# A change to a kernel

A Trainium2 kernel in Tile for eight cores. Each change is traced through the code before it is run; then its result is given, and at the end why.

## The inputs

From the reference program:

~~~python
D_MODEL = 1024
BATCH = 1
SEQ = 2048
DEPTH = 1
HEAD_DIM = 64
D_MIX = D_MODEL
D_RWKV = D_MIX // 2
D_FOX = D_MIX - D_RWKV
H_RWKV = D_RWKV // HEAD_DIM
H_FOX = D_FOX // HEAD_DIM
DECAY_LORA = 64
AAA_LORA = 64
Q_BLOCK = 128
NORM_EPS = 1e-6
GN_EPS = 64e-5
RW_COLS = 3 * D_RWKV + DECAY_LORA + AAA_LORA
FOX_COLS = 3 * D_FOX + H_FOX
GATE_COLS = D_MIX
D_IN_PROJ = RW_COLS + FOX_COLS + GATE_COLS
kernel_name = "hymba_rwkv7_fox_hybrid"
_first_inputs = setup_float32
_narrow_inputs = setup_float32
~~~

The reference program's inputs, by name, type and shape, before any split over the cores:

~~~text
x: bfloat16 [1, 2048, 1024]
norm_g: bfloat16 [1, 1024]
w_in: bfloat16 [1, 1024, 4232]
rw_mu: bfloat16 [1, 1664]
rw_w_up: bfloat16 [1, 64, 512]
rw_w0: bfloat16 [1, 512]
rw_a_up: bfloat16 [1, 64, 512]
rw_a0: bfloat16 [1, 512]
rw_k_k: bfloat16 [1, 512]
rw_k_a: bfloat16 [1, 512]
rw_r_k: bfloat16 [1, 8, 64]
rw_gn_g: bfloat16 [1, 512]
rw_gn_b: bfloat16 [1, 512]
fox_q_g: bfloat16 [1, 64]
fox_k_g: bfloat16 [1, 64]
fox_b_f: bfloat16 [1, 8]
w_out: bfloat16 [1, 1024, 1024]
final_g: bfloat16 [1024]
~~~

## The kernel

This version passes the check below.

~~~python
import math
from itertools import zip_longest
import numpy as np
import ml_dtypes
import concourse.bass as bass
import concourse.tile as tile
from concourse import mybir
F32 = mybir.dt.float32
BF = mybir.dt.bfloat16
ACT = mybir.ActivationFunctionType
ALU = mybir.AluOpType
AX = mybir.AxisListType
GROUPS = [list(range(8))]
NEG = -1.0e30
def input_shard_spec():
    every = ("core_a", "core_b", "hbm")
    spec = {nm: (None, every) for nm in ("rw_w0", "rw_a0", "rw_k_k", "rw_k_a", "rw_gn_g", "rw_gn_b")}
    spec["rw_r_k"] = (None, every, None)
    spec["rw_w_up"] = (None, None, every)
    spec["rw_a_up"] = (None, None, every)
    return spec
def _constants():
    i = np.arange(128)
    eye = np.eye(128)
    same = (i[:, None] // 64) == (i[None, :] // 64)
    s = (i % 64)[:, None]
    t = np.arange(64)[None, :]
    cols = {}
    cols["ident"] = eye
    cols["mq"] = np.where(i[None, :] > i[:, None], NEG, 0.0)
    cols["mk"] = np.where(i[None, :] < i[:, None], NEG, 0.0)
    cols["ones"] = same * 1.0
    cols["center"] = eye - same / 64.0
    strict = (s < t) * 1.0
    incl = (s <= t) * 1.0
    cols["m4"] = np.concatenate([strict, incl, strict, incl], 1)
    cols["eye2"] = (t == s) * 1.0
    def level(row, col, l):
        return ((row >> (l + 1)) == (col >> (l + 1))) & (((row >> l) & 1) == 1) & (((col >> l) & 1) == 0)
    cols["l0"] = level(s, t, 0) * 1.0
    for l in range(6):
        cols["lt%d" % l] = level(t, s, l) * 1.0
    where, at, parts = {}, 0, []
    for k, v in cols.items():
        where[k] = (at, v.shape[1])
        at += v.shape[1]
        parts.append(v)
    return np.concatenate(parts, 1).astype(np.float32), where
def kernel(tc, ins, outs):
    nc = tc.nc
    out = outs[0]
    x = ins["x"]
    w_in = ins["w_in"]
    const_np, where = _constants()
    ncol = const_np.shape[1]
    ctab = nc.inline_tensor(const_np.astype(ml_dtypes.bfloat16), name="ctab")
    ftab_np = np.zeros((128, 144), np.float32)
    ftab_np[0:8, 0:8] = np.triu(np.ones((8, 8)), 1)
    ftab_np[0:8, 8:16] = 1.0
    i128 = np.arange(128)
    ftab_np[:, 16:144] = (i128[:, None] % 64) == (i128[None, :] % 64)
    ftab = nc.inline_tensor(ftab_np, name="ftab")
    from contextlib import ExitStack
    with ExitStack() as es:
        cp = es.enter_context(tc.sbuf_pool(name="cp", bufs=1))
        wk = es.enter_context(tc.sbuf_pool(name="wk", bufs=2))
        pa = es.enter_context(tc.psum_pool(name="pa", bufs=4))
        psc = es.enter_context(tc.psum_pool(name="psc", bufs=3))
        po = es.enter_context(tc.psum_pool(name="po", bufs=1))
        hpb = es.enter_context(tc.sbuf_pool(name="hpb", bufs=1))
        mid = tc.sbuf_pool(name="mid", bufs=1)
        mp_ = mid.__enter__()
        def T2(name):
            return mp_.tile([128, 1024], BF, name=name)
        early = tc.sbuf_pool(name="early", bufs=1)
        ep_ = early.__enter__()
        def PA(shape=(128, 512), dt=F32):
            return pa.tile(list(shape), dt, name="pa_t", tag="pa")
        pid = nc.partition_id()
        idn = cp.tile([128, 128], BF, name="idn")
        consts = cp.tile([128, ncol - 128], BF, name="consts")
        def C(k):
            a, n = where[k]
            return idn[:] if k == "ident" else consts[:, a - 128:a - 128 + n]
        xa = ep_.tile([128, 2, 1024], BF, name="xa")
        def load_x(eng, j, q):
            eng.dma_start(out=xa[q * 64:q * 64 + 64, j, :], in_=x[0, bass.ds(pid * 64 + (q * 2 + j) * 512, 64), :])
        ngr = cp.tile([8, 128], BF, name="ngr")
        rows = cp.tile([12, 64], BF, name="rows")
        wl = ep_.tile([128, 8, 136], BF, name="wl")
        wv = w_in[0].rearrange("(k p) c -> p k c", p=128)
        wt = cp.tile([128, 8, 512], BF, name="wt")
        nc.scalar.preload_act_table_set("exp_and_others")
        nc.scalar.dma_start(out=idn[:], in_=ctab[:, 0:128])
        nc.sync.dma_start(out=ngr[:], in_=ins["norm_g"][0, :].rearrange("(k p) -> k p", p=128))
        load_x(nc.sync, 0, 0)
        load_x(nc.scalar, 0, 1)
        nc.sync.dma_start(out=wl[:, :, 0:128], in_=wv[:, :, 1536:1664])
        load_x(nc.scalar, 1, 0)
        load_x(nc.sync, 1, 1)
        nc.scalar.dma_start(out=wl[:, :, 128:136], in_=wv[:, :, 3200:3208])
        bfv = cp.tile([8, 1], BF, name="bfv")
        nc.sync.dma_start(out=rows[0:3, :], in_=ins["rw_mu"][0, 0:1536].rearrange("(i c) -> i c", i=3)[:, bass.ds(pid * 64, 64)])
        nc.scalar.dma_start(out=rows[3:5, :], in_=ins["rw_mu"][0, 1536:1664].rearrange("(i c) -> i c", i=2))
        nc.scalar.dma_start(out=bfv[:], in_=ins["fox_b_f"][0, :].rearrange("(p o) -> p o", o=1))
        for n, nm in enumerate(("rw_k_k", "rw_k_a", "rw_r_k", "rw_w0", "rw_a0", "fox_q_g", "fox_k_g")):
            src = ins[nm][0, :, :] if nm == "rw_r_k" else ins[nm][0:1, :]
            (nc.sync if n % 2 else nc.scalar).dma_start(out=rows[5 + n:6 + n, :], in_=src)
        offs = [0, 512, 1024, 2688, 3208, 3720, 1664, 2176]
        def load_w(eng, s):
            eng.dma_start(out=wt[:, :, s * 64:s * 64 + 64], in_=wv[:, :, bass.ds(pid * 64 + offs[s], 64)])
        load_w(nc.sync, 1)
        load_w(nc.sync, 0)
        load_w(nc.sync, 2)
        nc.scalar.dma_start(out=consts[:], in_=ctab[:, 128:])
        load_w(nc.sync, 6)
        load_w(nc.sync, 7)
        load_w(nc.sync, 3)
        ft = cp.tile([128, 144], F32, name="ft")
        nc.sync.dma_start(out=ft[:], in_=ftab[:])
        load_w(nc.sync, 4)
        load_w(nc.sync, 5)
        wup = cp.tile([128, 64], BF, name="wup")
        nc.sync.dma_start(out=wup[0:64, :], in_=ins["rw_w_up"][0])
        nc.sync.dma_start(out=wup[64:128, :], in_=ins["rw_a_up"][0])
        gnr = cp.tile([128, 2, 64], BF, name="gnr")
        nc.sync.dma_start(out=gnr[:, 0, :], in_=ins["rw_gn_g"][0, :].partition_broadcast(128))
        nc.sync.dma_start(out=gnr[:, 1, :], in_=ins["rw_gn_b"][0, :].partition_broadcast(128))
        eps6 = cp.tile([128, 4], F32, name="eps6")
        nc.vector.memset(eps6[:, 0:1], 1e-6)
        nc.vector.memset(eps6[:, 1:2], 64e-5)
        nc.vector.memset(eps6[:, 2:3], -0.5)
        nc.vector.memset(eps6[:, 3:4], 10.0 * math.log(2.0))
        qa = cp.tile([128, 2048], BF, name="qa")
        ka = cp.tile([128, 2048], BF, name="ka")
        pv = PA((128, 8), BF)
        nc.tensor.transpose(pv[:], ngr[:], C("ident")[0:8, 0:8])
        ng = cp.tile([128, 8], F32, name="ng")
        nc.vector.tensor_copy(ng[:], pv[:])
        ss = cp.tile([128, 2], F32, name="ss")
        xs = ep_.tile([128, 2, 1024], BF, name="xs")
        rs = cp.tile([128, 2], F32, name="rs")
        rt = cp.tile([128, 2], F32, name="rt")
        own = [ep_.tile([128, 9, 128], BF, name="own%d" % b) for b in range(2)]
        f_own = ep_.tile([8, 2, 2, 64], F32, name="f_own")
        hp = [hpb.tile([128, 8, 9, 128], BF, name="hp%d" % b, tag="hp%d" % b) for b in range(2)]
        f_all = cp.tile([8, 256], F32, name="f_all")
        bf32 = cp.tile([8, 1], F32, name="bf32")
        nc.vector.tensor_copy(bf32[:], bfv[:])
        for j in range(2):
            sq = wk.tile([128, 1024], BF, name="sq", tag="sq", bufs=1)
            nc.scalar.activation(sq[:], xa[:, j, :], ACT.Square, accum_out=ss[:, j:j + 1])
            nc.vector.tensor_scalar(rt[:, j:j + 1], ss[:, j:j + 1], 1.0 / 1024, 1e-6, ALU.mult, ALU.add)
            nc.gpsimd.tensor_tensor(rs[:, j:j + 1], rt[:, j:j + 1], eps6[:, 2:3], ALU.pow)
            nc.vector.tensor_scalar_mul(xs[:, j, :], xa[:, j, :], rs[:, j:j + 1])
            for k0 in (0, 4):
                pt = PA((128, 4, 128), BF)
                for k in range(4):
                    nc.tensor.transpose(pt[:, k, :], xs[:, j, (k0 + k) * 128:(k0 + k + 1) * 128], C("ident"))
                nc.vector.tensor_tensor(own[j][:, k0:k0 + 4, :], pt[:], ng[:, k0:k0 + 4].unsqueeze(2).to_broadcast([128, 4, 128]), ALU.mult)
            pl = PA((128, 128))
            for k in range(8):
                nc.tensor.matmul(pl[:], wl[:, k, 0:128], own[j][:, k, :], start=(k == 0), stop=(k == 7))
            nc.scalar.copy(own[j][:, 8, :], pl[:])
            pf = PA((8, 128))
            for k in range(8):
                nc.tensor.matmul(pf[:], wl[:, k, 128:136], own[j][:, k, :], start=(k == 0), stop=(k == 7))
            nc.vector.tensor_scalar_add(f_own[:, :, j, :], pf[:].rearrange("p (q t) -> p q t", q=2), bf32[:])
        with tc.collective(replica_groups=GROUPS, shared_outs=[h[:] for h in hp] + [f_all[:]], sems=3) as cc:
            def send(b):
                cc.remote_dma_broadcast_einops(
                    hp[b][:].rearrange("p r k t -> p r (k t)"), own[b][:].rearrange("p k t -> p (k t)"),
                    remote_sem=cc.sems[b], repeat="R p c -> S p R c")
            send(0)
            inc = cc.remote_dma_broadcast_einops(f_all[:], f_own[:].rearrange("p q j t -> p (q j t)"), remote_sem=cc.sems[2], rearrange="R S c -> S R c")
            send(1)
            cc.wait_inc(cc.sems[0], 16, acquire=[hp[0][:]])
            cc.wait_inc(cc.sems[2], inc, acquire=[f_all[:]])
            cc.wait_inc(cc.sems[1], 16, acquire=[hp[1][:]])
        pv = PA((128, 12))
        for h in range(2):
            nc.tensor.matmul(pv[h * 64:h * 64 + 64, :], rows[0:12, :], C("ident")[0:12, 0:12], start=True, stop=True)
        vec = cp.tile([128, 9], F32, name="vec")
        nc.vector.tensor_copy(vec[:, 0:3], pv[:, 0:3])
        nc.vector.tensor_copy(vec[0:64, 3:4], pv[0:64, 3:4])
        nc.vector.tensor_copy(vec[64:128, 3:4], pv[64:128, 4:5])
        nc.vector.tensor_copy(vec[:, 4:9], pv[:, 5:10])
        V = lambda i: vec[:, i:i + 1]
        omu = cp.tile([128, 4], F32, name="omu")
        nc.vector.tensor_scalar(omu[:], vec[:, 0:4], -1.0, 1.0, ALU.mult, ALU.add)
        hv = cp.tile([128, 9], F32, name="hv")
        nc.vector.tensor_scalar_mul(hv[:], vec[:], 0.5)
        oka = cp.tile([128, 1], F32, name="oka")
        nc.vector.tensor_scalar(oka[:], V(5), -0.5, 1.0, ALU.mult, ALU.add)
        gq = cp.tile([128, 1], F32, name="gq")
        nc.vector.tensor_copy(gq[64:128], pv[64:128, 11:12])
        nc.vector.tensor_scalar_mul(gq[0:64], pv[0:64, 10:11], 0.125)
        nc.vector.memset(qa[64:70, :], 1.0)
        nc.vector.memset(ka[64:70, :], 1.0)
        raw = {}
        for nm in ("r", "k", "v"):
            raw[nm] = ep_.tile([128, 1028], BF, name="raw_" + nm)
            nc.vector.memset(raw[nm][0:64, 1:2], 0.0)
        raw["l"] = ep_.tile([128, 2052], BF, name="raw_l")
        nc.vector.memset(raw["l"][:, 1:2], 0.0)
        mix = {nm: cp.tile([128, 1024], BF, name="mix_" + nm) for nm in ("r", "k", "v")}
        mix["l"] = L = ep_.tile([128, 2048], BF, name="mix_l")
        vfs = cp.tile([128, 1024], BF, name="vfs")
        def proj2(s, j):
            p = PA()
            for k in range(8):
                for h in range(2):
                    nc.tensor.matmul(p[h * 64:h * 64 + 64, :], wt[:, k, s * 64:s * 64 + 64], hp[j][:, :, k, h * 64:h * 64 + 64], start=(k == 0), stop=(k == 7))
            return p
        def projqk(b):
            p = PA()
            q = b // 2
            for k in range(8):
                nc.tensor.matmul(p[:], wt[:, k, 384:512], hp[b % 2][:, :, k, q * 64:q * 64 + 64], start=(k == 0), stop=(k == 7))
            s2 = wk.tile([128, 512], BF, name="s2", tag="b2")
            nc.scalar.activation(s2[:], p[:], ACT.Square)
            return p, s2
        def qknorm(b):
            p, s2 = qk[b]
            pn = PA()
            nc.tensor.matmul(pn[:], C("ones"), s2[:], start=True, stop=True)
            ms = wk.tile([128, 512], F32, name="ms", tag="f4", bufs=4)
            nc.scalar.activation(ms[:], pn[:], ACT.Ln, scale=1.0 / 64, bias=eps6[:, 0:1])
            rn = wk.tile([128, 512], F32, name="rn", tag="f4", bufs=4)
            nc.scalar.activation(rn[:], ms[:], ACT.Exp, scale=-0.5)
            bs = slice(b * 512, (b + 1) * 512)
            nc.vector.scalar_tensor_tensor(qa[0:64, bs], p[0:64, :], gq[0:64], rn[0:64, :], ALU.mult, ALU.mult)
            nc.vector.scalar_tensor_tensor(ka[0:64, bs], p[64:128, :], gq[64:128], rn[64:128, :], ALU.mult, ALU.mult)
        def projraw(nm, s, j):
            p = proj2(s, j)
            nc.scalar.copy(raw[nm][:, 2 + j * 512:2 + (j + 1) * 512], p[:])
            nc.vector.tensor_scalar_mul(mix[nm][:, j * 512:(j + 1) * 512], raw[nm][:, 2 + j * 512:2 + (j + 1) * 512], omu[:, s:s + 1])
        def lraw(j):
            for q in (0, 1):
                nc.vector.tensor_copy(
                    raw["l"][:, 2 + (q * 2 + j) * 512:2 + (q * 2 + j + 1) * 512].rearrange("p (r t) -> p r t", t=64),
                    hp[j][:, :, 8, q * 64:q * 64 + 64])
        def projv(j):
            p = proj2(3, j)
            nc.scalar.copy(vfs[:, j * 512:(j + 1) * 512], p[:])
        def domix(nm, idx):
            rw_ = raw[nm]
            nc.vector.tensor_copy(rw_[64:128, 1:2], rw_[0:64, 1025:1026])
            nc.vector.scalar_tensor_tensor(mix[nm][:], rw_[:, 1:1025], V(idx), mix[nm][:], ALU.mult, ALU.add)
        PEA = {mybir.EngineType.PE, mybir.EngineType.Activation}
        man = tc.manual_schedule(engines=PEA)
        man.__enter__()
        nc.scalar.preload_act_table_set("natural_log_exp_and_others")
        thw = mp_.tile([128, 16, 66], F32, name="thw")
        nc.vector.memset(thw[:, :, 0:2], 0.0)
        rst = mp_.tile([128, 16, 66], BF, name="rst")
        nc.vector.memset(rst[:], 1.0)
        nc.vector.memset(rst[:, :, 0:2], 0.0)
        tha = T2("tha")
        fa = ep_.tile([8, 256], F32, name="fa")
        fb = ep_.tile([8, 256], F32, name="fb")
        fc = ep_.tile([8, 4, 64], F32, name="fc")
        one8 = ep_.tile([8, 4, 64], F32, name="one8")
        nc.vector.memset(one8[:], 1.0)
        nc.vector.memset(one8[:, :, 0:1], 0.0)
        nc.scalar.activation(fa[:], f_all[:], ACT.Abs)
        nc.scalar.activation(fa[:], fa[:], ACT.Exp, scale=-1.0)
        nc.scalar.activation(fa[:], fa[:], ACT.Ln, bias=1.0)
        nc.vector.tensor_scalar_min(fb[:], f_all[:], 0.0)
        nc.vector.tensor_sub(fb[:], fa[:], fb[:])
        nc.vector.tensor_tensor_scan(fc[:].rearrange("p b t -> p (b t)"), one8[:].rearrange("p b t -> p (b t)"), fb[:], 0.0, ALU.mult, ALU.add)
        cex = cp.tile([8, 8], F32, name="cex")
        nc.vector.memset(cex[:], 0.0)
        nc.vector.tensor_copy(cex[:, 4:8], fc[:, :, 63])
        for b in range(3):
            nc.vector.tensor_add(cex[:, b + 1:b + 2], cex[:, b:b + 1], cex[:, 4 + b:5 + b])
        projraw("k", 1, 0)
        projraw("r", 0, 0)
        lraw(0)
        projraw("v", 2, 0)
        qk = {}
        qk[0] = projqk(0)
        projv(0)
        pc = PA((8, 4))
        nc.tensor.matmul(pc[:], ft[0:8, 0:8], cex[:, 4:8], start=True, stop=False)
        nc.tensor.matmul(pc[:], ft[0:8, 8:16], cex[:, 0:4], start=False, stop=True)
        off = cp.tile([8, 4], F32, name="off")
        nc.vector.tensor_copy(off[:], pc[:])
        dd = ep_.tile([8, 4, 64], F32, name="dd")
        nc.vector.tensor_add(dd[:], fc[:], off[:].unsqueeze(2).to_broadcast([8, 4, 64]))
        dp = ep_.tile([8, 3, 256], BF, name="dp")
        ddf = dd[:].rearrange("p b t -> p (b t)")
        for i in range(3):
            nc.vector.tensor_copy(dp[:, i, :], ddf)
            if i < 2:
                nc.vector.tensor_sub(ddf, ddf, dp[:, i, :])
        for i in range(3):
            for b in range(4):
                last = nc.sync.dma_start(
                    out=ka[64 + i:65 + i, b * 512:(b + 1) * 512].rearrange("o (r t) -> o r t", t=64),
                    in_=dp[:, i, b * 64:(b + 1) * 64])
        qknorm(0)
        projraw("k", 1, 1)
        lraw(1)
        for c in range(2):
            cs_ = slice(c * 1024, c * 1024 + 1024)
            nc.vector.tensor_scalar_mul(L[:, cs_], raw["l"][:, 2 + c * 1024:2 + (c + 1) * 1024], omu[:, 3:4])
            nc.vector.scalar_tensor_tensor(L[:, cs_], raw["l"][:, 1 + c * 1024:1 + (c + 1) * 1024], V(3), L[:, cs_], ALU.mult, ALU.add)
        projraw("r", 0, 1)
        nc.scalar.activation(L[0:64, :], L[0:64, :], ACT.Tanh)
        def wa(b):
            pw = PA()
            for h in range(2):
                nc.tensor.matmul(pw[h * 64:h * 64 + 64, :], wup[0:64, :], L[0:64, (b + 2 * h) * 512:(b + 2 * h + 1) * 512], start=True, stop=True)
            thb = wk.tile([128, 512], F32, name="thb", tag="f4", bufs=4)
            nc.scalar.activation(thb[:], pw[:], ACT.Tanh, scale=0.5, bias=hv[:, 7:8])
            nc.vector.tensor_scalar_add(thw[:, b * 8:b * 8 + 8, 2:66], thb[:].rearrange("p (c t) -> p c t", t=64), 1.0)
            pw2 = PA()
            for h in range(2):
                nc.tensor.matmul(pw2[h * 64:h * 64 + 64, :], wup[64:128, :], L[64:128, (b + 2 * h) * 512:(b + 2 * h + 1) * 512], start=True, stop=True)
            nc.scalar.activation(tha[:, b * 512:(b + 1) * 512], pw2[:], ACT.Tanh, scale=0.5, bias=hv[:, 8:9])
        domix("k", 1)
        domix("r", 0)
        projraw("v", 2, 1)
        qk[2] = projqk(2)
        wa(0)
        wa(1)
        cs = mp_.tile([128, 16, 66], F32, name="cs")
        nc.vector.tensor_tensor_scan(
            cs[:].rearrange("p c t -> p (c t)"), rst[:].rearrange("p c t -> p (c t)"), thw[:].rearrange("p c t -> p (c t)"), 0.0, ALU.mult, ALU.add)
        lam = 0.5 * math.exp(-0.5)
        ep = mp_.tile([128, 16, 66], BF, name="ep")
        em = mp_.tile([128, 16, 64], BF, name="em")
        nc.scalar.activation(ep[:], cs[:], ACT.Exp, scale=-lam)
        nc.scalar.activation(em[:], cs[:, :, 2:66], ACT.Exp, scale=lam)
        kkr = T2("kkr")
        nc.vector.tensor_scalar_mul(kkr[:], mix["k"][:], V(4))
        k2 = T2("k2")
        nc.vector.tensor_mul(k2[:], kkr[:], kkr[:])
        kk = T2("kk")
        def kknorm(b):
            bs = slice(b * 512, (b + 1) * 512)
            pn = PA()
            nc.tensor.matmul(pn[:], C("ones"), k2[:, bs], start=True, stop=True)
            km = wk.tile([128, 512], F32, name="km", tag="f4", bufs=4)
            nc.vector.tensor_scalar_max(km[:], pn[:], 1e-24)
            nc.scalar.activation(km[:], km[:], ACT.Ln, scale=float(2 ** 20))
            kn = wk.tile([128, 512], F32, name="kn", tag="f4", bufs=4)
            nc.scalar.activation(kn[:], km[:], ACT.Exp, scale=-0.5, bias=eps6[:, 3:4])
            nc.vector.tensor_mul(kk[:, bs], kkr[:, bs], kn[:])
        domix("v", 2)
        projv(1)
        nc.scalar.preload_act_table_set("natural_log_exp_and_others")
        qknorm(2)
        qk[1] = projqk(1)
        kknorm(0)
        kknorm(1)
        qk[3] = projqk(3)
        qknorm(1)
        qknorm(3)
        man.__exit__(None, None, None)
        early.__exit__(None, None, None)
        ar = cp.tile([128, 16, 2, 64], BF, name="ar")
        nb = cp.tile([128, 16, 64], BF, name="nb")
        kt = cp.tile([128, 16, 64], BF, name="kt")
        rkp = cp.tile([128, 1024], BF, name="rkp")
        rp = cp.tile([128, 16, 64], BF, name="rp")
        ect = cp.tile([128, 16], F32, name="ect")
        na = T2("na")
        nc.vector.tensor_scalar(na[:], tha[:], -0.5, -0.5, ALU.mult, ALU.add)
        kf = T2("kf")
        nc.vector.tensor_scalar(kf[:], tha[:], hv[:, 5:6], oka[:], ALU.mult, ALU.add)
        kp = T2("kp")
        nc.vector.tensor_mul(kp[:], mix["k"][:], kf[:])
        nb0 = T2("nb0")
        nc.vector.tensor_mul(nb0[:], kk[:], na[:])
        c3 = lambda a: a[:].rearrange("p (c t) -> p c t", t=64)
        art = mp_.tile([128, 16, 64], BF, name="art")
        nc.vector.tensor_mul(art[:], c3(kk), ep[:, :, 1:65])
        nc.scalar.copy(ar[:, :, 0, :], art[:])
        nc.vector.tensor_mul(ar[:, :, 1, :], c3(mix["r"]), ep[:, :, 2:66])
        nc.vector.tensor_mul(nb[:], c3(nb0), em[:])
        nc.vector.tensor_mul(kt[:], c3(kp), em[:])
        for h in range(2):
            for par in range(2):
                nc.scalar.copy(rp[par * 64:par * 64 + 64, h * 8:h * 8 + 8, :], ar[h * 64:h * 64 + 64, par::2, 1, :])
                q = 1 - par
                nc.vector.tensor_copy(ect[q * 64:q * 64 + 64, h * 8:h * 8 + 8], ep[h * 64:h * 64 + 64, par::2, 65])
        rk0 = T2("rk0")
        nc.gpsimd.tensor_mul(rk0[:], mix["r"][:], kp[:])
        nc.gpsimd.tensor_scalar(rkp[:], rk0[:], V(6), None, ALU.mult)
        rh = cp.tile([128, 16, 2, 64], BF, name="rh")
        nbt = cp.tile([128, 16, 64], BF, name="nbt")
        ktt = cp.tile([128, 16, 64], BF, name="ktt")
        vt = cp.tile([128, 16, 64], BF, name="vt")
        vb = cp.tile([128, 16, 64], BF, name="vb")
        va = cp.tile([128, 16, 65], BF, name="va")
        nc.vector.memset(va[:, :, 64:65], 2.0)
        half = lambda d: d.rearrange("p (h m) c -> p m h c", h=2)
        def tok(src, dst, eng):
            p = PA((128, 8, 128), BF)
            for m in range(8):
                nc.tensor.transpose(p[:, m, :], src(m), C("ident"))
            eng(half(dst), p[:].rearrange("p m (h c) -> p m h c", h=2))
        flat = lambda a: (lambda m: a[:, 2 * m:2 * m + 2, :].rearrange("p c t -> p (c t)"))
        plain = lambda a: (lambda m: a[:, m * 128:(m + 1) * 128])
        tok(plain(vfs), va[:, :, 0:64], nc.scalar.copy)
        tok(flat(art), rh[:, :, 0, :], nc.vector.tensor_copy)
        tok(flat(nb), nbt[:], nc.vector.tensor_copy)
        tok(flat(kt), ktt[:], nc.scalar.copy)
        for m0 in (0, 4):
            p = PA((128, 4, 128))
            for m in range(4):
                nc.tensor.matmul(p[:, m, :], plain(mix["v"])(m0 + m), C("center"), start=True, stop=True)
            nc.scalar.copy(half(vt[:])[:, m0:m0 + 4], p[:].rearrange("p m (h c) -> p m h c", h=2))
        mid.__exit__(None, None, None)
        lp = es.enter_context(tc.sbuf_pool(name="late", bufs=1, reuse_waits="tile"))
        am = lp.tile([128, 16, 4, 64], BF, name="am")
        wu = lp.tile([128, 16, 2, 64], BF, name="wu")
        rpr = lp.tile([128, 16, 64], BF, name="rpr")
        pt_ = lp.tile([128, 16, 2, 64], BF, name="pt_")
        nc.gpsimd.memset(pt_[:], 0.0)
        qq = lp.tile([128, 16, 64], F32, name="qq")
        H = lp.tile([128, 17, 64], BF, name="H")
        nc.vector.memset(H[:, 0, :], 0.0)
        yt = lp.tile([128, 16, 128], BF, name="yt")
        sgt = lp.tile([128, 16, 128], BF, name="sgt")
        G1 = lp.tile([128, 16, 64], BF, name="G1")
        B1 = lp.tile([128, 16, 64], BF, name="B1")
        bon = lp.tile([128, 16], F32, name="bon")
        def chunks(T):
            h, m = T // 8, T % 8
            for par in range(2):
                yield h, m, par, 2 * m + par, slice(h * 64, h * 64 + 64), slice(par * 64, par * 64 + 64)
        m4 = C("m4").rearrange("p (g t) -> p g t", t=64)
        b8 = lambda k: C(k).unsqueeze(1).to_broadcast([128, 8, 64])
        def group(g):
            gs = slice(g * 8, g * 8 + 8)
            for T0 in range(g * 8, g * 8 + 8, 2):
                p = PA((128, 2, 4, 64))
                for i in range(2):
                    for h, m, par, c, hsl, psl in chunks(T0 + i):
                        nc.tensor.matmul(p[psl, i, 0:2, :], nb[hsl, c, :], ar[hsl, c, :, :], start=True, stop=True)
                        nc.tensor.matmul(p[psl, i, 2:4, :], kt[hsl, c, :], ar[hsl, c, :, :], start=True, stop=True)
                nc.vector.tensor_tensor(am[:, T0:T0 + 2], p[:], m4.unsqueeze(1).to_broadcast([128, 2, 4, 64]), ALU.mult)
            p = PA((128, 8, 64))
            for i in range(8):
                for h, m, par, c, hsl, psl in chunks(g * 8 + i):
                    nc.tensor.matmul(p[psl, i, :], ar[hsl, c, 0, :], nb[hsl, c, :], start=True, stop=True)
            yield
            A = wk.tile([128, 8, 64], BF, name="A", tag="tm")
            nc.vector.tensor_tensor(A[:], p[:], b8("l0"), ALU.mult)
            X = wk.tile([128, 8, 64], BF, name="X", tag="X", bufs=4)
            XT = wk.tile([128, 8, 64], BF, name="XT", tag="XT", bufs=4)
            nc.vector.tensor_tensor(X[:], A[:], b8("eye2"), ALU.add)
            tm = wk.tile([128, 8, 64], BF, name="tm", tag="tm")
            nc.vector.tensor_tensor(tm[:], am[:, gs, 0, :], b8("lt0"), ALU.mult)
            nc.vector.tensor_tensor(XT[:], tm[:], b8("eye2"), ALU.add)
            cts = {}
            for l in range(1, 6):
                ct = wk.tile([128, 8, 64], BF, name="ct%d" % l, tag="ct%d" % l, bufs=2)
                eng = nc.vector if l == 1 else nc.gpsimd
                eng.tensor_tensor(ct[:], am[:, gs, 0, :], b8("lt%d" % l), ALU.mult)
                cts[l] = ct
            p = PA((128, 8, 64))
            for i in range(8):
                T = g * 8 + i
                for h, m, par, c, hsl, psl in chunks(T):
                    nc.tensor.matmul(p[psl, i, :], am[psl, T, 2, :], vt[psl, T, :], start=True, stop=True)
            nc.scalar.copy(rh[:, gs, 1, :], p[:])
            for l in range(1, 6):
                yield
                ct = cts[l]
                pz = PA((128, 8, 64))
                for i in range(8):
                    for h, m, par, c, hsl, psl in chunks(g * 8 + i):
                        nc.tensor.matmul(pz[psl, i, :], ct[psl, i, :], X[psl, i, :], start=True, stop=True)
                Z = wk.tile([128, 8, 64], BF, name="Z", tag="Z")
                nc.scalar.copy(Z[:], pz[:])
                p2 = PA((128, 8, 64))
                for i in range(8):
                    for h, m, par, c, hsl, psl in chunks(g * 8 + i):
                        nc.tensor.matmul(p2[psl, i, :], Z[psl, i, :], XT[psl, i, :], start=True, stop=True)
                if l < 5:
                    p1 = PA((128, 8, 64))
                    for i in range(8):
                        for h, m, par, c, hsl, psl in chunks(g * 8 + i):
                            nc.tensor.matmul(p1[psl, i, :], XT[psl, i, :], Z[psl, i, :], start=True, stop=True)
                    Xn = wk.tile([128, 8, 64], BF, name="Xn", tag="X", bufs=4)
                    nc.vector.tensor_tensor(Xn[:], p1[:], X[:], ALU.add)
                    X = Xn
                XTn = wk.tile([128, 8, 64], BF, name="XTn", tag="XT", bufs=4)
                nc.vector.tensor_tensor(XTn[:], p2[:], XT[:], ALU.add)
                XT = XTn
            yield
            for i0 in range(0, 8, 4):
                p = PA((128, 4, 2, 64))
                for i in range(4):
                    T = g * 8 + i0 + i
                    for h, m, par, c, hsl, psl in chunks(T):
                        nc.tensor.matmul(p[psl, i, :, :], XT[psl, i0 + i, :], rh[psl, T, :, :], start=True, stop=True)
                nc.scalar.copy(wu[:, g * 8 + i0:g * 8 + i0 + 4], p[:])
            yield
            p = PA((128, 8, 64))
            for i in range(8):
                T = g * 8 + i
                for h, m, par, c, hsl, psl in chunks(T):
                    nc.tensor.matmul(p[psl, i, :], wu[psl, T, 0, :], nbt[psl, T, :], start=True, stop=True)
            for par in range(2):
                psl = slice(par * 64, par * 64 + 64)
                nc.vector.tensor_tensor(pt_[psl, gs, 1 - par, :], p[psl], C("eye2")[psl].unsqueeze(1).to_broadcast([64, 8, 64]), ALU.add)
            p = PA((128, 8, 64))
            for i in range(8):
                T = g * 8 + i
                for h, m, par, c, hsl, psl in chunks(T):
                    qsl = slice((1 - par) * 64, (1 - par) * 64 + 64)
                    nc.tensor.matmul(p[qsl, i, :], nbt[psl, T, :], wu[psl, T, 1, :], start=True, stop=False)
                    nc.tensor.matmul(p[qsl, i, :], ktt[psl, T, :], vt[psl, T, :], start=False, stop=True)
            nc.vector.tensor_tensor(qq[:, gs], p[:], ect[:, gs].unsqueeze(2).to_broadcast([128, 8, 64]), ALU.mult)
            p = PA((128, 8, 64))
            for i in range(8):
                T = g * 8 + i
                for h, m, par, c, hsl, psl in chunks(T):
                    nc.tensor.matmul(p[psl, i, :], wu[psl, T, 0, :], am[psl, T, 1, :], start=True, stop=True)
            nc.vector.tensor_tensor(rpr[:, gs], p[:], rp[:, gs], ALU.add)
        def chain(g):
            for cg in range(g * 16, g * 16 + 16):
                if cg == 31:
                    continue
                T, par = cg // 2, cg % 2
                q = 1 - par
                Tn = (cg + 1) // 2
                qsl = slice(q * 64, q * 64 + 64)
                if cg == 0:
                    nc.vector.tensor_copy(H[qsl, Tn, :], qq[qsl, T, :])
                    continue
                psl = slice(par * 64, par * 64 + 64)
                p = PA((128, 64))
                nc.tensor.matmul(p[:], pt_[psl, T, :, :], H[psl, T, :], start=True, stop=True)
                nc.vector.scalar_tensor_tensor(H[qsl, Tn, :], p[qsl, :], ect[qsl, T:T + 1], qq[qsl, T, :], ALU.mult, ALU.add)
        def bonus():
            p = PA((128, 8, 128), BF)
            for m in range(8):
                nc.tensor.transpose(p[:, m, :], mix["v"][:, m * 128:(m + 1) * 128], C("ident"))
            nc.scalar.copy(half(vb[:]), p[:].rearrange("p m (h c) -> p m h c", h=2))
            pb = PA((128, 8, 2))
            for m in range(8):
                nc.tensor.matmul(pb[:, m, :], rkp[:, m * 128:(m + 1) * 128], C("ones")[:, 0:128:64], start=True, stop=True)
            nc.vector.tensor_scalar_mul(bon[:].rearrange("p (h m) -> p m h", h=2), pb[:], 0.5)
        nc.vector.tensor_scalar_mul(gnr[:], gnr[:], 0.5)
        def gates(b):
            p = PA((128, 4, 128))
            q, j = b // 2, b % 2
            for i in range(4):
                for k in range(8):
                    for e in range(2):
                        nc.tensor.matmul(p[e * 64:e * 64 + 64, i, :], hp[j][:, 2 * i + e, k, q * 64:q * 64 + 64], wt[:, k, 256:384], start=(k == 0), stop=(k == 7))
            th = wk.tile([128, 4, 128], F32, name="th", tag="f4", bufs=4)
            nc.scalar.activation(th[:], p[:], ACT.Tanh, scale=0.5)
            bs = slice(b * 4, b * 4 + 4)
            nc.vector.scalar_tensor_tensor(sgt[:, bs, :], th[:], 1.0, p[:], ALU.add, ALU.mult)
            nc.gpsimd.tensor_tensor(G1[:, bs], sgt[:, bs, 0:64], gnr[:, 0, :].unsqueeze(1).to_broadcast([128, 4, 64]), ALU.mult)
            t1 = wk.tile([128, 4, 64], F32, name="tb", tag="tb", bufs=1)
            nc.gpsimd.tensor_tensor(t1[:], vb[:, bs], bon[:, bs].unsqueeze(2).to_broadcast([128, 4, 64]), ALU.mult)
            nc.gpsimd.tensor_tensor(t1[:], t1[:], gnr[:, 1, :].unsqueeze(1).to_broadcast([128, 4, 64]), ALU.add)
            nc.gpsimd.tensor_tensor(B1[:, bs], t1[:], sgt[:, bs, 0:64], ALU.mult)
        gp = [lp.tile([128, 4, 128], BF, name="gp%d" % i) for i in range(2)]
        zt = lp.tile([128, 128], BF, name="zt")
        nc.vector.memset(zt[:], 0.0)
        for g_ in gp:
            nc.gpsimd.memset(g_[:], 0.0)
            nc.gpsimd.memset(g_[:, :, 0:3], 1.0)
        def fox_max(G):
            mp = wk.tile([128, 4, 4], F32, name="mp", tag="mp")
            if G < 3:
                nc.vector.memset(mp[:], NEG)
            for i4 in range(4):
                i = G * 4 + i4
                for kb in range(G + 1):
                    n = 512 if kb < G else (i4 + 1) * 128
                    p = psc.tile([128, 512], F32, name="ps_t", tag="ps")
                    nc.tensor.matmul(p[:, :n], qa[0:67, i * 128:(i + 1) * 128], ka[0:67, kb * 512:kb * 512 + n], start=True, stop=(kb < G))
                    if kb == G:
                        nc.tensor.matmul(p[:, n - 128:n], C("ident"), C("mq"), start=False, stop=True)
                    nc.vector.reduce_max(mp[:, i4, kb:kb + 1], p[:, :n], AX.X)
            gm = wk.tile([128, 4], F32, name="gm", tag="gm")
            nc.vector.tensor_reduce(gm[:], mp[:], AX.X, ALU.max, negate=True)
            g_ = gp[G % 2]
            for i in range(3):
                nc.vector.tensor_copy(g_[:, :, 3 + i], gm[:])
                if i < 2:
                    nc.vector.tensor_sub(gm[:], gm[:], g_[:, :, 3 + i])
            p = psc.tile([128, 512], F32, name="pg_t", tag="ps")
            for i4 in range(4):
                nc.tensor.matmul(p[:, i4 * 128:(i4 + 1) * 128], g_[:, i4, :], C("ident"), start=True, stop=True)
            nc.vector.tensor_copy(qa[64:70, G * 512:(G + 1) * 512], p[0:6, :])
        def fox_out(G):
            acc = po.tile([128, 4, 65], F32, name="po_t", tag="po")
            nj = 4 * G + 4
            nc.tensor.matmul(acc[:], zt[:], va[:, 0:4, :], start=True, stop=False)
            for j in range(nj):
                if j and j % 4 == 0:
                    yield
                i0 = max(0, j - 4 * G)
                q0 = i0 * 128
                p = psc.tile([128, 512], F32, name="pt_t", tag="ps")
                diag = j >= 4 * G
                nc.tensor.matmul(p[:, q0:512], ka[0:70, j * 128:(j + 1) * 128], qa[0:70, G * 512 + q0:(G + 1) * 512], start=True, stop=not diag)
                if diag:
                    nc.tensor.matmul(p[:, q0:q0 + 128], C("ident"), C("mk"), start=False, stop=True)
                e = wk.tile([128, 512], BF, name="e", tag="e", bufs=3)
                nc.scalar.activation(e[:, q0:512], p[:, q0:512], ACT.Exp)
                for i4 in range(i0, 4):
                    nc.tensor.matmul(acc[:, i4, :], e[:, i4 * 128:(i4 + 1) * 128], va[:, j, :], start=False, stop=(j == nj - 1 and i4 == 3))
            rl = wk.tile([128, 4, 1], F32, name="rl", tag="rl")
            nc.vector.reciprocal(rl[:], acc[:, :, 64:65])
            gs = slice(G * 4, G * 4 + 4)
            ob = wk.tile([128, 4, 64], BF, name="ob", tag="ob")
            nc.vector.tensor_tensor(ob[:], acc[:, :, 0:64], rl[:].to_broadcast([128, 4, 64]), ALU.mult)
            nc.vector.tensor_tensor(yt[:, gs, 64:128], ob[:], sgt[:, gs, 64:128], ALU.mult)
        def rw_out(b):
            bs = slice(b * 4, b * 4 + 4)
            p = PA((128, 4, 64))
            for i in range(4):
                T = b * 4 + i
                for par in range(2):
                    psl = slice(par * 64, par * 64 + 64)
                    o = p[psl, i, :]
                    nc.tensor.matmul(o, am[psl, T, 3, :], vt[psl, T, :], start=True, stop=False)
                    nc.tensor.matmul(o, am[psl, T, 1, :], wu[psl, T, 1, :], start=False, stop=False)
                    nc.tensor.matmul(o, rpr[psl, T, :], H[psl, T, :], start=False, stop=True)
            y2 = wk.tile([128, 4, 64], F32, name="y2", tag="y2")
            nc.scalar.activation(y2[:], p[:], ACT.Square)
            vr = wk.tile([128, 4, 1], F32, name="vr", tag="vr")
            nc.vector.tensor_reduce(vr[:, :, 0], y2[:], AX.X, ALU.add)
            nc.vector.tensor_scalar(vr[:], vr[:], 1.0 / 64, 64e-5, ALU.mult, ALU.add)
            nc.gpsimd.tensor_tensor(vr[:], vr[:], eps6[:, 2:3].unsqueeze(1).to_broadcast([128, 4, 1]), ALU.pow)
            yn = wk.tile([128, 4, 64], BF, name="yn", tag="yn")
            nc.vector.tensor_tensor(yn[:], p[:], vr[:].to_broadcast([128, 4, 64]), ALU.mult)
            nc.vector.tensor_tensor(yn[:], yn[:], G1[:, bs], ALU.mult)
            nc.vector.tensor_tensor(yt[:, bs, 0:64], yn[:], B1[:, bs], ALU.add)
        wo = lp.tile([128, 8, 1024], BF, name="wo")
        xr = lp.tile([128, 4, 512], BF, name="xr")
        fg = lp.tile([128, 512], BF, name="fg")
        with tc.issue_after(last.ins):
            nc.sync.dma_start(out=wo[0:64], in_=ins["w_out"][0, 0:512, :].rearrange("(r p) d -> p r d", p=64))
            nc.sync.dma_start(out=wo[64:128], in_=ins["w_out"][0, 512:1024, :].rearrange("(r p) d -> p r d", p=64))
            for d in range(2):
                ds = slice(d * 64, d * 64 + 64)
                nc.sync.dma_start(out=xr[ds], in_=x[0].rearrange("(b n) c -> n b c", b=4)[bass.ds(pid * 64, 64), :, d * 512:(d + 1) * 512])
                nc.sync.dma_start(out=fg[ds, :], in_=ins["final_g"][d * 512:(d + 1) * 512].partition_broadcast(64))
        og = {}
        yas = [lp.tile([128, 8, 64], BF, name="ya%d" % b) for b in range(4)]
        tcc = []
        def tailA(b):
            p = PA((128, 4, 128), BF)
            for i in range(4):
                nc.tensor.transpose(p[:, i, :], yt[:, b * 4 + i, :], C("ident"))
            yo = wk.tile([128, 8, 64], BF, name="yo", tag="yo")
            nc.vector.tensor_copy(yo[:].rearrange("p s t -> p (s t)"), p[:].rearrange("p i t -> p (i t)"))
            cc = tcc[0]
            inc = cc.remote_dma_broadcast_einops(yas[b][:], yo[:], remote_sem=cc.sems[b], rearrange="R p S t -> S p R t")
            cc.wait_inc(cc.sems[b], inc, acquire=[yas[b][:]])
        def tailB(b):
            ya = yas[b]
            p = PA()
            for r in range(8):
                for d in range(2):
                    nc.tensor.matmul(p[d * 64:d * 64 + 64, :], ya[:, r, :], wo[:, r, d * 512:(d + 1) * 512], start=(r == 0), stop=(r == 7))
            res = wk.tile([128, 512], F32, name="res", tag="f4", bufs=4)
            nc.vector.tensor_tensor(res[:], p[:], xr[:, b, :], ALU.add)
            sq = wk.tile([128, 1024], BF, name="sq", tag="sq", bufs=1)
            fs = wk.tile([128, 1], F32, name="fs", tag="fs")
            nc.scalar.activation(sq[:, 0:512], res[:], ACT.Square, accum_out=fs[:])
            pf = PA((128, 1))
            nc.tensor.matmul(pf[:], ft[:, 16:144], fs[:], start=True, stop=True)
            fr = wk.tile([128, 1], F32, name="fr", tag="fr")
            nc.vector.tensor_scalar(fr[:], pf[:], 1.0 / 1024, 1e-6, ALU.mult, ALU.add)
            nc.gpsimd.tensor_tensor(fr[:], fr[:], eps6[:, 2:3], ALU.pow)
            oo = wk.tile([128, 512], BF, name="oo", tag="b2")
            nc.vector.scalar_tensor_tensor(oo[:], res[:], fr[:], fg[:], ALU.mult, ALU.mult)
            o = og[b]
            cc = tcc[0]
            inc = cc.remote_dma_broadcast_einops(o, oo[:], remote_sem=cc.sems[4 + b], repeat="R p c -> S p R c")
            cc.wait_inc(cc.sems[4 + b], inc, acquire=[o])
            for d in range(2):
                (nc.sync if d else nc.scalar).dma_start(
                    out=out[0, b * 512:(b + 1) * 512, d * 512:(d + 1) * 512].rearrange("(r t) c -> t r c", r=8), in_=o[d * 64:d * 64 + 64])
        def open_tail():
            for h in range(2):
                t = hpb.tile([128, 8, 9, 128], BF, name="og%d" % h, tag="hp%d" % h)
                v = t[:].rearrange("p r k t -> p (r k t)")
                for e in range(2):
                    og[2 * h + e] = v[:, e * 4096:(e + 1) * 4096].rearrange("p (r c) -> p r c", r=8)
            cm = tc.collective(replica_groups=GROUPS, shared_outs=[y[:] for y in yas] + [og[b] for b in range(4)], sems=8)
            tcc.append(es.enter_context(cm))
        def run(gen):
            for _ in gen:
                pass
        run(zip_longest(group(0), group(1)))
        chain(0)
        chain(1)
        fox_max(0)
        bonus()
        gates(0)
        gates(1)
        run(fox_out(0))
        fox_max(1)
        gates(2)
        gates(3)
        open_tail()
        rw_out(0)
        tailA(0)
        run(fox_out(1))
        fox_max(2)
        rw_out(1)
        tailA(1)
        rw_out(2)
        tailB(0)
        fox_max(3)
        run(fox_out(2))
        rw_out(3)
        tailA(2)
        tailB(1)
        f3 = fox_out(3)
        next(f3)
        next(f3)
        tailB(2)
        run(f3)
        tailA(3)
        tailB(3)
~~~

## The check

Each version is built for the chip and then run in the instruction-level simulator with its race detector on. The run must end, and the outputs must be finite and agree with the reference within bounds. A version can fail by a data race, a semaphore race, a deadlock, NaN or inf, wrong values, a read of memory that it has not written, or a refusal by the build. The simulator fills memory that was never written with NaN and refuses most reads of bytes that still belong to an earlier tile. Tile gives a tile its slot at its first write; tiles of one tag take their slots in the order in which the code first writes them, while other ready work may be reordered; a deadlock over slots is found when the kernel is built.

## Change 1, to the kernel above

~~~diff
--- before.py
+++ after.py
@@ -76,6 +76,8 @@
         ep_ = early.__enter__()
         def PA(shape=(128, 512), dt=F32):
             return pa.tile(list(shape), dt, name="pa_t", tag="pa")
+        def SC(shape=(128, 512), dt=F32):
+            return psc.tile(list(shape), dt, name="ps_t", tag="ps")
         pid = nc.partition_id()
         idn = cp.tile([128, 128], BF, name="idn")
         consts = cp.tile([128, ncol - 128], BF, name="consts")
@@ -213,7 +215,7 @@
                     nc.tensor.matmul(p[h * 64:h * 64 + 64, :], wt[:, k, s * 64:s * 64 + 64], hp[j][:, :, k, h * 64:h * 64 + 64], start=(k == 0), stop=(k == 7))
             return p
         def projqk(b):
-            p = PA()
+            p = SC() if b else PA()
             q = b // 2
             for k in range(8):
                 nc.tensor.matmul(p[:], wt[:, k, 384:512], hp[b % 2][:, :, k, q * 64:q * 64 + 64], start=(k == 0), stop=(k == 7))
@@ -222,7 +224,7 @@
             return p, s2
         def qknorm(b):
             p, s2 = qk[b]
-            pn = PA()
+            pn = SC() if b else PA()
             nc.tensor.matmul(pn[:], C("ones"), s2[:], start=True, stop=True)
             ms = wk.tile([128, 512], F32, name="ms", tag="f4", bufs=4)
             nc.scalar.activation(ms[:], pn[:], ACT.Ln, scale=1.0 / 64, bias=eps6[:, 0:1])
@@ -322,17 +324,12 @@
         domix("k", 1)
         domix("r", 0)
         projraw("v", 2, 1)
-        qk[2] = projqk(2)
         wa(0)
         wa(1)
         cs = mp_.tile([128, 16, 66], F32, name="cs")
         nc.vector.tensor_tensor_scan(
             cs[:].rearrange("p c t -> p (c t)"), rst[:].rearrange("p c t -> p (c t)"), thw[:].rearrange("p c t -> p (c t)"), 0.0, ALU.mult, ALU.add)
         lam = 0.5 * math.exp(-0.5)
-        ep = mp_.tile([128, 16, 66], BF, name="ep")
-        em = mp_.tile([128, 16, 64], BF, name="em")
-        nc.scalar.activation(ep[:], cs[:], ACT.Exp, scale=-lam)
-        nc.scalar.activation(em[:], cs[:, :, 2:66], ACT.Exp, scale=lam)
         kkr = T2("kkr")
         nc.vector.tensor_scalar_mul(kkr[:], mix["k"][:], V(4))
         k2 = T2("k2")
@@ -348,16 +345,15 @@
             kn = wk.tile([128, 512], F32, name="kn", tag="f4", bufs=4)
             nc.scalar.activation(kn[:], km[:], ACT.Exp, scale=-0.5, bias=eps6[:, 3:4])
             nc.vector.tensor_mul(kk[:, bs], kkr[:, bs], kn[:])
+        nc.scalar.preload_act_table_set("natural_log_exp_and_others")
+        kknorm(0)
+        kknorm(1)
+        ep = mp_.tile([128, 16, 66], BF, name="ep")
+        em = mp_.tile([128, 16, 64], BF, name="em")
+        nc.scalar.activation(ep[:], cs[:], ACT.Exp, scale=-lam)
+        nc.scalar.activation(em[:], cs[:, :, 2:66], ACT.Exp, scale=lam)
         domix("v", 2)
         projv(1)
-        nc.scalar.preload_act_table_set("natural_log_exp_and_others")
-        qknorm(2)
-        qk[1] = projqk(1)
-        kknorm(0)
-        kknorm(1)
-        qk[3] = projqk(3)
-        qknorm(1)
-        qknorm(3)
         man.__exit__(None, None, None)
         early.__exit__(None, None, None)
         ar = cp.tile([128, 16, 2, 64], BF, name="ar")
@@ -377,13 +373,13 @@
         c3 = lambda a: a[:].rearrange("p (c t) -> p c t", t=64)
         art = mp_.tile([128, 16, 64], BF, name="art")
         nc.vector.tensor_mul(art[:], c3(kk), ep[:, :, 1:65])
-        nc.scalar.copy(ar[:, :, 0, :], art[:])
+        nc.vector.tensor_copy(ar[:, :, 0, :], art[:])
         nc.vector.tensor_mul(ar[:, :, 1, :], c3(mix["r"]), ep[:, :, 2:66])
         nc.vector.tensor_mul(nb[:], c3(nb0), em[:])
         nc.vector.tensor_mul(kt[:], c3(kp), em[:])
         for h in range(2):
             for par in range(2):
-                nc.scalar.copy(rp[par * 64:par * 64 + 64, h * 8:h * 8 + 8, :], ar[h * 64:h * 64 + 64, par::2, 1, :])
+                nc.gpsimd.tensor_copy(rp[par * 64:par * 64 + 64, h * 8:h * 8 + 8, :], ar[h * 64:h * 64 + 64, par::2, 1, :])
                 q = 1 - par
                 nc.vector.tensor_copy(ect[q * 64:q * 64 + 64, h * 8:h * 8 + 8], ep[h * 64:h * 64 + 64, par::2, 65])
         rk0 = T2("rk0")
@@ -420,7 +416,7 @@
         rpr = lp.tile([128, 16, 64], BF, name="rpr")
         pt_ = lp.tile([128, 16, 2, 64], BF, name="pt_")
         nc.gpsimd.memset(pt_[:], 0.0)
-        qq = lp.tile([128, 16, 64], F32, name="qq")
+        qq = lp.tile([128, 16, 64], BF, name="qq")
         H = lp.tile([128, 17, 64], BF, name="H")
         nc.vector.memset(H[:, 0, :], 0.0)
         yt = lp.tile([128, 16, 128], BF, name="yt")
@@ -483,11 +479,13 @@
                         nc.tensor.matmul(p2[psl, i, :], Z[psl, i, :], XT[psl, i, :], start=True, stop=True)
                 if l < 5:
                     p1 = PA((128, 8, 64))
+                    for psl in (slice(0, 64), slice(64, 128)):
+                        nc.tensor.matmul(p1[psl], C("eye2")[psl], X[psl], start=True, stop=False)
                     for i in range(8):
                         for h, m, par, c, hsl, psl in chunks(g * 8 + i):
-                            nc.tensor.matmul(p1[psl, i, :], XT[psl, i, :], Z[psl, i, :], start=True, stop=True)
+                            nc.tensor.matmul(p1[psl, i, :], XT[psl, i, :], Z[psl, i, :], start=False, stop=(i == 7))
                     Xn = wk.tile([128, 8, 64], BF, name="Xn", tag="X", bufs=4)
-                    nc.vector.tensor_tensor(Xn[:], p1[:], X[:], ALU.add)
+                    nc.scalar.copy(Xn[:], p1[:])
                     X = Xn
                 XTn = wk.tile([128, 8, 64], BF, name="XTn", tag="XT", bufs=4)
                 nc.vector.tensor_tensor(XTn[:], p2[:], XT[:], ALU.add)
@@ -516,7 +514,7 @@
                     qsl = slice((1 - par) * 64, (1 - par) * 64 + 64)
                     nc.tensor.matmul(p[qsl, i, :], nbt[psl, T, :], wu[psl, T, 1, :], start=True, stop=False)
                     nc.tensor.matmul(p[qsl, i, :], ktt[psl, T, :], vt[psl, T, :], start=False, stop=True)
-            nc.vector.tensor_tensor(qq[:, gs], p[:], ect[:, gs].unsqueeze(2).to_broadcast([128, 8, 64]), ALU.mult)
+            nc.scalar.copy(qq[:, gs], p[:])
             p = PA((128, 8, 64))
             for i in range(8):
                 T = g * 8 + i
@@ -531,25 +529,24 @@
                 q = 1 - par
                 Tn = (cg + 1) // 2
                 qsl = slice(q * 64, q * 64 + 64)
-                if cg == 0:
-                    nc.vector.tensor_copy(H[qsl, Tn, :], qq[qsl, T, :])
-                    continue
                 psl = slice(par * 64, par * 64 + 64)
                 p = PA((128, 64))
-                nc.tensor.matmul(p[:], pt_[psl, T, :, :], H[psl, T, :], start=True, stop=True)
-                nc.vector.scalar_tensor_tensor(H[qsl, Tn, :], p[qsl, :], ect[qsl, T:T + 1], qq[qsl, T, :], ALU.mult, ALU.add)
+                nc.tensor.matmul(p[:], C("ident")[qsl, :], qq[qsl, T, :], start=True, stop=(cg == 0))
+                if cg:
+                    nc.tensor.matmul(p[:], pt_[psl, T, :, :], H[psl, T, :], start=False, stop=True)
+                nc.scalar.activation(H[qsl, Tn, :], p[qsl, :], ACT.Copy, scale=ect[qsl, T:T + 1])
         def bonus():
-            p = PA((128, 8, 128), BF)
+            p = SC((128, 8, 128), BF)
             for m in range(8):
                 nc.tensor.transpose(p[:, m, :], mix["v"][:, m * 128:(m + 1) * 128], C("ident"))
             nc.scalar.copy(half(vb[:]), p[:].rearrange("p m (h c) -> p m h c", h=2))
-            pb = PA((128, 8, 2))
+            pb = SC((128, 8, 2))
             for m in range(8):
                 nc.tensor.matmul(pb[:, m, :], rkp[:, m * 128:(m + 1) * 128], C("ones")[:, 0:128:64], start=True, stop=True)
             nc.vector.tensor_scalar_mul(bon[:].rearrange("p (h m) -> p m h", h=2), pb[:], 0.5)
         nc.vector.tensor_scalar_mul(gnr[:], gnr[:], 0.5)
         def gates(b):
-            p = PA((128, 4, 128))
+            p = SC((128, 4, 128))
             q, j = b // 2, b % 2
             for i in range(4):
                 for k in range(8):
@@ -701,6 +698,9 @@
         chain(0)
         chain(1)
         fox_max(0)
+        for b in (1, 2, 3):
+            qk[b] = projqk(b)
+            qknorm(b)
         bonus()
         gates(0)
         gates(1)
~~~

### Trace

1. The diff in order.
 - `SC()` allocates from `psc`, tag `ps`, 3 bufs, one bank each.
 - `projqk` and `qknorm` use `SC` for b = 1, 2, 3 and run after `fox_max(0)`.
 - `ep`, `em` and the table preload move around `kknorm`.
 - The `ar` copy goes to VectorE and the `rp` copies to GpSimd.
 - `qq` becomes BF and is filled by an unscaled `nc.scalar.copy`.
 - `p1` is seeded with X by a matmul and `Xn` becomes a ScalarE copy.
 - `chain` puts two matmuls into one `PA` tile, evacuated by `ACT.Copy` with `scale=ect`.
 - `bonus` and `gates` move to `psc`.

2. Moved q/k work: does anything read blocks 1 to 3 too early? `fox_max(0)` has `kb in range(1)` and i = 0..3, so it reads `qa[0:67, 0:512]` and `ka[0:67, 0:512]`, both block 0. Those come from `qknorm(0)`, still in its old place, from the `ka[64+i]` DMAs and from the memsets of rows 64:70. `fox_max(1)` is the first reader of block 1 and follows the loop `for b in (1, 2, 3)`. The last block, columns 1536:2048, is read first by `fox_max(3)`. No read precedes its writer.

3. Does the move outlive a pool? `early` and `mid` have been exited by then. `projqk` reads `wt` (`cp`) and `hp` (`hpb`); `qknorm` reads `gq`, `eps6`, `consts` and `wk` tiles. None is in a closed pool. `hp` is retaken only in `open_tail`, after the last `gates`.

4. `ps` slots: after `fox_max(0)`, the loop takes p1, pn1, p2, pn2, p3, pn3. With 3 slots, pn2 and p3 need slots that earlier tiles give up: the readers of p1 are the square and the two `scalar_tensor_tensor` of `qknorm(1)`, that of pn1 is the first Ln, and all of them are already written. `bonus` p is 8*128*2 = 2048 bytes, one bank, and `gates` p is 4*128*4 = 2048. No slot waits on later work, so no cycle forms.

5. `ep`/`em` after `kknorm`: `cs` is written before; `kknorm` needs `kkr` and `k2`, written just above it. The first reader of `ep` is `art`, later on. `tag="f4"` still has each km and kn consumed within its call. Nothing is unwritten.

6. `rp` on GpSimd: source and destination are both SBUF, so the PSUM ban does not apply. Start partitions are 0 or 64 on each side. The Trainium skill does not say that a start shift is barred there. `ar[:, :, 1, :]` is written by VectorE before, and Tile adds the wait across engines.

7. `p1`: seed for psl = 0:64 writes `p1[0:64]`, 8*64 = 512 fp32 columns, `start=True`; then 64:128 likewise. The zero regions are quadrants 0-1 and 2-3 of the bank, so neither seed clears the other. For i = 0, 3 and 7 the product lands with `start=False` on set bits and adds. `C("eye2")[psl]` is a 64 by 64 identity, so the seed equals X. Row tile and output quadrants pair up: rows 0:64 only write 0:64, rows 64:128 only 64:128. `fox_out` likewise leaves only the final region with `stop`. The sum is X + product, as before.

8. `chain` algebra: formerly H = ect*(P H) + ect*raw; now ect*(raw + P H). For cg=0, T=0, par=0, q=1: the result is ect*raw, as before. cg=1: q=0, Tn=1, `H[0:64, 1]`. cg=30: par=0, T=15, q=1, Tn=15; cg=31 is skipped. `C("ident")[qsl, :]` places raw in rows qsl and zeros elsewhere; `p[qsl]` is read. BF `qq` matches the BF identity, and a bf16 exponent covers raw sizes near exp(0.303*128). Values hold.

9. `chain` PSUM placement: may its two matmuls share a bank? For cg=1, par=1, q=0: `C("ident")[qsl, :]` with `qq[qsl]` contracts partitions 0:64, array row tile 0. Then `pt_[psl, T, :, :]` with `H[psl]` contracts 64:128, row tile 64. Both write `p[:]`, 128 partitions by 64 columns: the same bank, all four quadrants. At cg=16, q=1, the tiles swap: 64 then 0. cg=30 is like cg=16. So from cg=1 on each step has a pair of different row tiles on identical words.

10. What orders that pair? Tile gives two TensorE writes queue order only. The second waits for `H[psl, T]`, written by ScalarE at cg-1, whose own wait is on the cg-1 matmul. At cg=1 the identity matmul is issued after that cg-1 matmul, so the H semaphore says nothing of it. No other line waits for it. The Trainium skill's PSUM page states that different row tiles may not access one bank at once, that software must keep them apart, and that same bank and quadrant raised the collision with 4 or more columns; here there are 64.

11. Could program order close it? The Trainium skill's TensorE page states that matmuls start and complete in program order, yet also that different row groups run concurrently, about 4 ns apart. Order of start therefore does not keep the two writes apart. The wait on H often leaves a gap, but when H is already there, after a slot wait for instance, they can run back to back.

12. Is this new? The older `chain` had one matmul per tile. `rw_out` mixes row tiles in a bank, but rows 0:64 write partitions 0:64 and rows 64:128 the others, in different quadrants. In `group` each tile has one h, hence one row tile per quadrant. `fox_max` pairs K=67 with K=128, both from row 0. The overlap on one quadrant appears only with this change.

13. Weighing: steps 2 to 8 close. The exposed place is the identity seed in `chain`, two row tiles accumulating into one bank with nothing between them but queue order. If the race detector covers row tiles, it meets this at cg=1. If it takes the PE queue as order, the values are right and the run would end well. The forecast is a bank conflict in `chain`, with real doubt about detection.

Verdict before the run: it fails with a data race (chance of passing: 44 in 100).

### Result

The version failed with a data race.

~~~text
concourse.bass_interp.WorkerRaceCondition: Worker process crashed during simulation: 1 (exit code 1), 2 (exit code 1), 3 (exit code 1), 4 (exit code 1), 5 (exit code 1), 6 (exit code 1), 7 (exit code 1), 8 (exit code 1)
Worker 1 raised bass_rust.PsumBankConflict: PSUM bank conflict (core 0): PE WRITE(pa_t_1641) and the earlier PE WRITE(pa_t_1641) both use PSUM bank 0, partitions 0-31, and nothing orders them: the earlier instruction is PE instruction #2066 and engine PE is only synchronized with PE instructions through #2062. PSUM collision: two Tensor Engine matmuls from different row tiles (stationary operands at SBUF partitions 0 and 64, tiling mode 64x128) write the same PSUM bank quadrant (partitions 0-127 and 0-127) without ordering. The PE array runs different row tiles of one tiling mode concurrently; [cut]
Prior Instruction I-1642 :  PE Matmult wait:S[Activation_88]>=66 out=[dt.float32@pa_t_1641_set:[[64, 128], [1, 64]]] in=[dt.bfloat16@qq_692_set:[[1024, 64], [1, 64]], dt.bfloat16@idn_125_set:[[128, 64], [1, 128]]] start_tensor_calc=True stop_tensor_calc=False tile_size=(64, 128) tile_position=(0, 0) ldweights=False  layer=timed_kernel
Current Instruction I-1643 :  PE Matmult wait:S[Activation_88]>=67 out=[dt.float32@pa_t_1641_set:[[64, 128], [1, 64]]] in=[dt.bfloat16@H_693_set+69632:[[1088, 64], [1, 64]], dt.bfloat16@pt__690_set+131072:[[2048, 64], [1, 128]]] start_tensor_calc=False stop_tensor_calc=True tile_size=(64, 128) tile_position=(64, 0) ldweights=False  update:S[PE_88]++1 layer=timed_kernel
Prior Instruction Traceback:
File "kernel.py", line 698, in kernel
chain(0)
File "kernel.py", line 534, in chain
nc.tensor.matmul(p[:], C("ident")[qsl, :], qq[qsl, T, :], start=True, stop=(cg == 0))
~~~

## Trying a fix

Steps 9 and 10 found it: prior I-1642, PE #2066, is the `idn` seed at tile (0, 0); I-1643 is `pt_` times `H` at (64, 0), both on `pa_t_1641`, with PE ordered only through #2062. `qq` must share the product's row tile.

~~~diff
--- before.py
+++ after.py
@@ -512,7 +512,6 @@
                 T = g * 8 + i
                 for h, m, par, c, hsl, psl in chunks(T):
-                    qsl = slice((1 - par) * 64, (1 - par) * 64 + 64)
-                    nc.tensor.matmul(p[qsl, i, :], nbt[psl, T, :], wu[psl, T, 1, :], start=True, stop=False)
-                    nc.tensor.matmul(p[qsl, i, :], ktt[psl, T, :], vt[psl, T, :], start=False, stop=True)
+                    nc.tensor.matmul(p[psl, i, :], nbt[psl, T, :], wu[psl, T, 1, :], start=True, stop=False)
+                    nc.tensor.matmul(p[psl, i, :], ktt[psl, T, :], vt[psl, T, :], start=False, stop=True)
             nc.scalar.copy(qq[:, gs], p[:])
             p = PA((128, 8, 64))
@@ -532,7 +531,7 @@
                 psl = slice(par * 64, par * 64 + 64)
                 p = PA((128, 64))
-                nc.tensor.matmul(p[:], C("ident")[qsl, :], qq[qsl, T, :], start=True, stop=(cg == 0))
+                nc.tensor.matmul(p[qsl, :], C("eye2")[psl], qq[psl, T, :], start=True, stop=(cg == 0))
                 if cg:
-                    nc.tensor.matmul(p[:], pt_[psl, T, :, :], H[psl, T, :], start=False, stop=True)
+                    nc.tensor.matmul(p[qsl, :], pt_[psl, T, q, :], H[psl, T, :], start=False, stop=True)
                 nc.scalar.activation(H[qsl, Tn, :], p[qsl, :], ACT.Copy, scale=ect[qsl, T:T + 1])
         def bonus():
~~~

`qq` now holds each raw term on `psl`, so both matmuls of a step read rows `psl` and write `p[qsl]`: one row tile, queue order suffices. `eye2` carries row r to output r, and `pt_[psl, T, q, :]` is the half that was kept, so values stand. The activation reads only `p[qsl]`, all written. The final values, with the moved q/k work and bf16 `qq` in them, have not been reached by the run and are the remaining risk, a moderate one. Chance of passing: 86 in 100.

The patched version passed the check.

The run confirms that the two matmuls of a `chain` step no longer collide and that the values stay within bounds; the patched version was not run on a chip. It cures the fault: seed and product share row tile `psl`, with no wait added. "`qq` must share the product's row tile" is too strong: ordering the pair would also do. It gives up only the 128-column form, so the zeroed half of `pt_` goes unread.

## Why change 1 failed

The deciding rule, from the PSUM page that step 10 cites, is that different row tiles may not write one PSUM bank and quadrant at the same time, and that software has to keep them apart. Before the change `chain` put one matmul in each tile, and VectorE added `qq`, so no pair existed. The same page measured error 1004 for such pairs at 4 or more columns; whether this pair overlaps on a chip was not run.

The trace in hindsight. The forecast was right, and steps 9 and 10 decided it. The result settles step 13's doubt: the detector does cover row tiles, and it stops at cg=1.

Step 12 gives an incomplete reason: "In `group` each tile has one h, hence one row tile per quadrant". Products contracting over `psl` have two row tiles, 0 and 64, in one tile; they stay apart because each `par` writes its own half of the partitions. The conclusion there stands.

The patched version keeps the X seed, the BF `qq` and the moved q/k work, so the places that steps 2 to 8 examined produce no failure in its simulator run.

To carry over. When a matmul is added to an accumulation in an existing PSUM tile, compare the SBUF start partitions of the operands of all matmuls that write each bank and quadrant: different row tiles of one tiling mode there can collide unless a wait or an explicit drain orders the later matmul after the earlier one is complete, and TensorE queue order alone does not separate them.
